# A change to a kernel

A Trainium2 kernel in Tile for eight cores. Each change is traced through the code before it is run; then its result is given, and at the end why.

## The inputs

From the reference program:

~~~python
D_MODEL = 2048
BATCH = 1
SEQ = 256
DEPTH = 1
MLA_HEADS = 8
Q_LORA = 512
KV_LORA = 512
QK_NOPE = 128
QK_ROPE = 64
V_DIM = 128
ROPE_THETA = 10000.0
Q_BLOCK = 128
DIL_HEADS = 8
DIL_DIM = 128
DIL_PATTERNS = ((128, 1), (512, 4), (2048, 16))
DIL_BLOCK = 64
N_BRANCH = 2
D_FF = -(-8 * D_MODEL // (3 * 256)) * 256
RMS_EPS = 1e-6
NEG_INF = -1e30
D_IN = Q_LORA + KV_LORA + QK_ROPE + 3 * DIL_HEADS * DIL_DIM + N_BRANCH * D_MODEL
kernel_name = "hybrid_mla_dilated_gated_encoder"
_drawn_inputs = setup_float32
def setup_float32(seed: int = 0) -> dict:
    key = jax.random.key(0)
    ks = jax.random.split(key, 22)
    def dense(k, fan_in, fan_out):
        return jax.random.normal(k, (DEPTH, fan_in, fan_out), jnp.float32) * fan_in ** -0.5
    def gain(k, n):
        return 1.0 + 0.05 * jax.random.normal(k, (DEPTH, n), jnp.float32)
    return {
        "x": jax.random.normal(ks[0], (BATCH, SEQ, D_MODEL), jnp.float32),
        "g_mix": gain(ks[1], D_MODEL),
        "w_in": dense(ks[2], D_MODEL, D_IN),
        "b_gate": 0.02 * jax.random.normal(ks[3], (DEPTH, N_BRANCH * D_MODEL), jnp.float32),
        "g_cq": gain(ks[4], Q_LORA),
        "w_uq": dense(ks[5], Q_LORA, MLA_HEADS * (QK_NOPE + QK_ROPE)),
        "g_ckv": gain(ks[6], KV_LORA),
        "w_ukv": dense(ks[7], KV_LORA, MLA_HEADS * (QK_NOPE + V_DIM)),
        "g_q_nope": gain(ks[8], QK_NOPE),
        "g_q_rope": gain(ks[9], QK_ROPE),
        "g_k_nope": gain(ks[10], QK_NOPE),
        "g_k_rope": gain(ks[11], QK_ROPE),
        "g_q_dil": gain(ks[12], DIL_DIM),
        "g_k_dil": gain(ks[13], DIL_DIM),
        "w_o_mla": dense(ks[14], MLA_HEADS * V_DIM, D_MODEL),
        "w_o_dil": dense(ks[15], DIL_HEADS * DIL_DIM, D_MODEL),
        "w_o": dense(ks[16], D_MODEL, D_MODEL),
        "g_ffn": gain(ks[17], D_MODEL),
        "w_gate_up": dense(ks[18], D_MODEL, 2 * D_FF),
        "w_down": dense(ks[19], D_FF, D_MODEL),
    }
def setup_float32(seed=0):
    import zlib
    import numpy as np
    out = dict(_drawn_inputs(seed))
    spreads = {}
    factors = {'g_mix': 3.71,
     'b_gate': 8.0,
     'g_cq': 8.0,
     'g_ckv': 8.0,
     'g_q_nope': 8.0,
     'g_q_rope': 8.0,
     'g_k_nope': 8.0,
     'g_k_rope': 8.0,
     'g_q_dil': 8.0,
     'g_k_dil': 8.0,
     'g_ffn': 7.393}
    for name, (base, spread) in spreads.items():
        noise = np.random.default_rng([zlib.crc32(name.encode()), seed]).standard_normal(out[name].shape)
        drawn = base * np.exp(spread * noise) if base else spread * noise
        out[name] = __import__('jax').numpy.asarray(drawn.astype(out[name].dtype))
    for name, factor in factors.items():
        out[name] = (out[name] * factor).astype(out[name].dtype)
    return out
def setup_inputs():
    return {k: jnp.asarray(v).astype(jnp.bfloat16) for k, v in setup_float32(0).items()}
~~~

## The kernel

This version passes the check below.

~~~python
import numpy as np
from concourse import mybir
import concourse.bass as bass
from concourse.libnrt import TRN2_NUM_CORES_PER_NODE
from concourse.replica_groups import get_cc_xor_peer_info
F32 = mybir.dt.float32
F16 = mybir.dt.float16
BF = mybir.dt.bfloat16
ACT = mybir.ActivationFunctionType
ALU = mybir.AluOpType
AX = mybir.AxisListType
EPS = 1e-6
CORES = ("core_a", "core_b", "hbm")
def input_shard_spec():
    col = (None, None, CORES)
    return {
        "w_uq": col,
        "w_ukv": col,
        "w_o_mla": col,
        "w_o_dil": col,
        "w_o": col,
        "w_down": col,
        "g_ffn": (None, CORES),
    }
def _consts():
    inv = (np.float32(10000.0) ** (-np.arange(0, 64, 2, dtype=np.float32) / np.float32(64))).astype(np.float32)
    ang = np.arange(256, dtype=np.float32)[:, None] * inv[None, :]
    cos, sin = np.cos(ang).astype(np.float32), np.sin(ang).astype(np.float32)
    rope = np.concatenate([cos, cos, -sin, sin], axis=1).reshape(2, 128, 128).transpose(1, 0, 2).reshape(128, 256)
    i = np.arange(256)
    d = np.abs(i[:, None] - i[None, :])
    cnt = (d <= 64).astype(np.float64) + (d % 4 == 0) + (d % 16 == 0)
    bias = np.stack([
        np.where(cnt > 0, -(2.0 ** -(h + 1)) * d + np.log(np.maximum(cnt, 1)), -1e30) for h in range(8)
    ]).astype(np.float32)
    return np.eye(128, dtype=np.float16), np.ascontiguousarray(rope), np.ascontiguousarray(bias)
def kernel(tc, ins, outs):
    with tc.manual_schedule(engines={mybir.EngineType.PE, mybir.EngineType.SP, mybir.EngineType.Activation, mybir.EngineType.DVE, mybir.EngineType.Pool}):
        _kernel(tc, ins, outs)
def _kernel(tc, ins, outs):
    nc = tc.nc
    out = outs[0]
    id_np, rope_np, bias_np = _consts()
    id_d = nc.inline_tensor(id_np, name="id_tab")
    rope_d = nc.inline_tensor(rope_np, name="rope_tab")
    bias_d = nc.inline_tensor(bias_np, name="bias_tab")
    PE, V, A, G = nc.tensor, nc.vector, nc.scalar, nc.gpsimd
    with tc.sbuf_pool(name="sb", bufs=1) as sb, tc.psum_pool(name="ps", bufs=1) as pp:
        def ps(bank, shape, dt=F32):
            return pp.tile(shape, dt, name=f"ps{bank}", tag=f"b{bank}")
        SYNC = mybir.DependencyInfo(mybir.DependencyClass.Sync, mybir.DependencyReason.DATA)
        id16 = sb.tile([128, 128], F16, name="id16")
        xt = sb.tile([128, 2, 2048], BF, name="xt", tag="wo")
        xv = ins["x"][0].rearrange("(b p) c -> p b c", p=128)
        nc.sync.dma_start(out=xt[:, 0, :], in_=xv[:, 0, :])
        A.dma_start(out=id16[:], in_=id_d[:, :])
        A.dma_start(out=xt[:, 1, :], in_=xv[:, 1, :])
        vec = sb.tile([16, 128], BF, name="vec")
        vec2 = sb.tile([18, 128], BF, name="vec2")
        rows = lambda n: ins[n][0].rearrange("(a b) -> a b", b=128)
        A.dma_start(out=vec[:], in_=rows("g_mix"))
        pid = nc.sync.partition_id()
        par = V.partition_id() % 2
        own, other = par * 128, (1 - par) * 128
        G.dma_start(out=vec2[0:4, :], in_=rows("g_cq"))
        G.dma_start(out=vec2[4:8, :], in_=rows("g_ckv"))
        for i, n in enumerate(("g_q_dil", "g_k_dil", "g_q_nope", "g_k_nope")):
            G.dma_start(out=vec2[8 + i:9 + i, :], in_=rows(n))
        G.dma_start(out=vec2[12:14, :], in_=rows("g_ffn"))
        grow = sb.tile([1, 128], BF, name="grow")
        G.dma_start(out=grow[:, 0:64], in_=ins["g_q_rope"][0:1, :])
        G.dma_start(out=grow[:, 64:128], in_=ins["g_k_rope"][0:1, :])
        win = ins["w_in"][0].rearrange("(k p) c -> p k c", p=128)
        wc = sb.tile([128, 16, 128], BF, name="wc", tag="wc")
        reg = sb.tile([128, 15360], BF, name="reg")
        wqk = reg[:, 0:4096].rearrange("p (k c) -> p k c", k=8)
        wv = reg[:, 4096:6144].rearrange("p (k c) -> p k c", k=8)
        wg = reg[:, 7168:15360].rearrange("p (k s c) -> p k s c", k=16, s=2)
        wkr = sb.tile([128, 16, 8], BF, name="wkr")
        wuq = sb.tile([128, 4, 192], BF, name="wuq")
        wukv = sb.tile([128, 4, 256], BF, name="wukv")
        bias = sb.tile([128, 2, 256], F32, name="bias", tag="bias")
        rope = sb.tile([128, 2, 128], F32, name="rope")
        wod = sb.tile([128, 8, 256], BF, name="wod")
        woa = sb.tile([128, 8, 256], BF, name="woa", tag="woa")
        xr = sb.tile([128, 2, 256], BF, name="xr")
        wgu0 = sb.tile([128, 16, 2, 320], BF, name="wgu0")
        wgu1 = reg[:, 0:12288].rearrange("p (k s c) -> p k s c", k=16, s=2)
        wdn = sb.tile([128, 8, 5, 256], BF, name="wdn")
        done = []
        W = 4
        def load(out, in_, after=None):
            d = nc.sync.dma_start(out=out, in_=in_)
            if len(done) >= W:
                tc.add_manual_dep(d.ins, done[-W].ins.name, SYNC, reason="queue depth")
            if after is not None:
                tc.add_manual_dep(d.ins, after.ins.name, SYNC, reason="queue order")
            done.append(d)
        def halves(n=2):
            return [slice(h * (16 // n), (h + 1) * (16 // n)) for h in range(n)]
        for ks in halves():
            load(wc[:, ks, :], win[:, ks, bass.ds(pid * 128, 128)])
        bg = ins["b_gate"][0].rearrange("(s c) -> s c", s=2)
        load(vec2[14:18, :], bg[:, bass.ds(pid * 256, 256)].rearrange("s (a b) -> s a b", b=128))
        def load_pair(dst, j, after=None):
            load(dst, win[:, bass.ds(pid % 2 * 8, 8), bass.ds(pid // 2 * 256 + (1088 + 1024 * j), 256)], after)
        def load_g(s, h, after=None):
            load(wg[:, halves()[h], s, :], win[:, halves()[h], bass.ds(pid * 256 + (4160 + 2048 * s), 256)], after)
        for j in range(2):
            load_pair(wqk[:, :, j * 256:(j + 1) * 256], j)
        load(wkr[:], win[:, :, bass.ds(pid * 8 + 1024, 8)])
        load(wuq[:], ins["w_uq"][0].rearrange("(k p) c -> p k c", p=128))
        load(wukv[:], ins["w_ukv"][0].rearrange("(k p) c -> p k c", p=128))
        qkm = sb.tile([128, 4, 256], F16, name="qkm")
        epsc = sb.tile([128, 1], F32, name="epsc")
        ones = sb.tile([128, 128], F32, name="ones")
        onesb = sb.tile([128, 128], BF, name="onesb")
        warm = sb.tile([128, 512], BF, name="warm")
        V.memset(warm[:], 0.0)
        V.memset(epsc[:], EPS)
        V.memset(ones[:], 1.0)
        V.memset(onesb[:], 1.0)
        V.memset(qkm[:], 0.0)
        A.preload_act_table_set("natural_log_exp_and_others")
        idbf = sb.tile([128, 128], BF, name="idbf")
        call = sb.tile([128, 8, 128], F32, name="call")
        call16 = call[:].bitcast(F16)
        callb = call[:].bitcast(BF)
        cst = sb.tile([128, 8, 18], F32, name="cst")
        stall = sb.tile([128, 8, 2], F32, name="stall")
        oall = [sb.tile([128, 8, 256], BF, name=f"oall{i}") for i in range(2)]
        zall = [sb.tile([128, 8, 256], BF, name=f"zall{i}") for i in range(2)]
        h2 = sb.tile([128, 2, 8, 256], BF, name="h2")
        a5 = sb.tile([128, 8, 256], BF, name="a5")
        o2 = sb.tile([64, 8, 256], BF, name="o2")
        rqk = sb.tile([128, 2, 2, 128], F16, name="rqk")
        rv = sb.tile([128, 2, 128], F16, name="rv")
        h2all = [h2[:, i] for i in range(2)]
        aall = [oall[0][:], oall[1][:], zall[0][:], zall[1][:], callb, a5[0:64]]
        outall = [h2[:, i] for i in range(2)]
        stages = [call, cst, stall, *oall, *zall, h2, a5, o2, rqk, rv]
        with tc.collective(replica_groups=[list(range(8))], shared_outs=[d[:] for d in stages], sems=20) as cc:
            nsem = [0]
            def gather(dst, src):
                sem = cc.sems[nsem[0]]
                nsem[0] += 1
                inc = cc.remote_dma_broadcast_einops(dst, src, remote_sem=sem, repeat="R p f -> S p R f")
                cc.wait_inc(sem, inc, acquire=[dst])
            def swap(dst, src):
                sem = cc.sems[nsem[0]]
                nsem[0] += 1
                for arm in tc.SwitchCoreId([mybir.EngineType.Pool], n=TRN2_NUM_CORES_PER_NODE):
                    peer = get_cc_xor_peer_info(arm.logical, 1, node_id_4=arm.node_id_4)
                    cc.remote_dma(dst, src, remote_sem=sem, pid=peer.peer_pid, routing_id=peer.peer_routing_id, dma_engine_mask=peer.peer_dma_mask)
                cc.wait_inc(sem, 16, acquire=[dst])
            def keep_warm(bank, n):
                p = ps(bank, [128, 512])
                for _ in range(n):
                    PE.matmul(p[:], warm[:, 0:128], warm[:], start=True, stop=True)
            keep_warm(6, 10)
            hT = sb.tile([128, 16, 256], F16, name="hT")
            sx = sb.tile([128, 2, 2], F32, name="sx")
            rx = sb.tile([128, 2], F32, name="rx")
            dg = sb.tile([128, 2, 128], F16, name="dg")
            jka = sb.tile([128, 1024], BF, name="jka", tag="jka")
            jkv = sb.tile([128, 1152], BF, name="jkv", tag="jkv")
            def squares(tb, n):
                A.activation(jka[:, 0:n], xt[:, tb, 0:n], ACT.Square, accum_out=sx[:, tb, 0:1])
                V.scalar_tensor_tensor(jkv[:, 0:2048 - n], xt[:, tb, n:2048], 1.0, xt[:, tb, n:2048], ALU.mult, ALU.mult, accum_out=sx[:, tb, 1:2])
            def diag(tb):
                V.scalar_tensor_tensor(rx[:, tb:tb + 1], sx[:, tb, 0:1], 2048 * EPS, sx[:, tb, 1:2], ALU.add, ALU.add)
                A.activation(rx[:, tb:tb + 1], rx[:, tb:tb + 1], ACT.Ln, scale=1.0 / 2048)
                A.activation(rx[:, tb:tb + 1], rx[:, tb:tb + 1], ACT.Exp, scale=-0.5)
                A.mul(dg[:, tb, :], id16[:], rx[:, tb:tb + 1])
            def turn(tb, q, on_v):
                ts = slice(tb * 128, (tb + 1) * 128)
                p_x = ps(tb * 4 + q, [128, 4, 128])
                for j in range(4):
                    k = q * 4 + j
                    PE.matmul(p_x[:, j, :], xt[:, tb, k * 128:(k + 1) * 128], dg[:, tb, :], start=True, stop=True)
                if on_v:
                    V.tensor_tensor(hT[:, q * 4:q * 4 + 4, ts], p_x[:], gm[:, q * 4:q * 4 + 4].unsqueeze(2).broadcast_to([128, 4, 128]), ALU.mult)
                else:
                    for j in range(4):
                        k = q * 4 + j
                        A.mul(hT[:, k, ts], p_x[:, j, :], gm[:, k:k + 1])
            squares(0, 1024)
            diag(0)
            V.tensor_copy(idbf[:], id16[:])
            p_v = ps(7, [128, 16], BF)
            PE.transpose(p_v[:], vec[:], idbf[0:16, 0:16])
            gm = sb.tile([128, 16], F32, name="gm")
            squares(1, 960)
            V.tensor_copy(gm[:], p_v[:])
            diag(1)
            turn(0, 0, True)
            turn(0, 1, False)
            turn(0, 2, True)
            turn(0, 3, False)
            keep_warm(6, 4)
            turn(1, 0, True)
            turn(1, 1, False)
            turn(1, 2, True)
            turn(1, 3, True)
            def hsta(k, tb):
                return hT[:, k, tb * 128:(tb + 1) * 128]
            p_c = ps(0, [128, 256])
            for k in range(16):
                PE.matmul(p_c[:], wc[:, k, :], hT[:, k, :], start=k == 0, stop=k == 15)
            p_s = ps(1, [128, 18])
            p_v2 = ps(7, [128, 18], BF)
            PE.transpose(p_v2[:], vec2[:], idbf[0:18, 0:18])
            vT = sb.tile([128, 18], F32, name="vT")
            p_gr = ps(6, [128, 128])
            PE.matmul(p_gr[:], onesb[0:1, :], grow[:], start=True, stop=True)
            for tb in range(2):
                for k in range(16):
                    PE.matmul(p_s[:, 2 + 8 * tb:10 + 8 * tb], hsta(k, tb), wkr[:, k, :], start=k == 0, stop=k == 15)
            pay = sb.tile([128, 128], F32, name="pay")
            pay16 = pay[:].bitcast(F16)
            csq = sb.tile([128, 256], BF, name="csq")
            hown = sb.tile([128, 8, 256], F16, name="hown")
            V.tensor_copy(hown[:], hT[:, bass.ds(par * 8, 8), :])
            pay_i = V.tensor_copy(pay16, p_c[:])
            gather(call[:], pay[:])
            A.activation(csq[:], pay16, ACT.Square)
            for tb in range(2):
                PE.matmul(p_s[:, tb:tb + 1], csq[:, tb * 128:(tb + 1) * 128], onesb[:, 0:1], start=True, stop=True)
            pst = sb.tile([128, 18], F32, name="pst")
            pi = V.tensor_copy(pst[:], p_s[:])
            gather(cst[:], pst[:])
            V.tensor_copy(vT[:], p_v2[:])
            gr = sb.tile([128, 2, 64], F32, name="gr")
            A.copy(gr[:], p_gr[:].rearrange("p (a b) -> p a b", a=2))
            hb = sb.tile([128, 4], F32, name="hb")
            V.tensor_scalar(hb[:], vT[:, 14:18], 0.5, None, ALU.mult)
            gg = sb.tile([128, 2], F32, name="gg")
            V.tensor_tensor(gg[:], vT[:, 8:12:2], vT[:, 9:12:2], ALU.mult)
            wuq16 = sb.tile([128, 4, 192], F16, name="wuq16")
            wukv16 = sb.tile([128, 4, 256], F16, name="wukv16")
            def fold(k):
                V.tensor_scalar(wuq16[:, k, 0:64], wuq[:, k, 128:192], vT[:, k:k + 1], None, ALU.mult)
                V.tensor_scalar(wuq16[:, k, 64:192], wuq[:, k, 0:128], vT[:, k:k + 1], None, ALU.mult)
                V.tensor_scalar(wukv16[:, k, :], wukv[:, k, :], vT[:, 4 + k:5 + k], None, ALU.mult)
            fold(0)
            p_qk = [ps(2 + tb, [128, 2, 256]) for tb in range(2)]
            p_vd = ps(0, [128, 2, 256])
            pqk = sb.tile([128, 2, 2, 128], F16, name="pqk")
            pv_ = sb.tile([128, 2, 128], F16, name="pv_")
            def mm_qk(tb):
                for k in range(8):
                    PE.matmul(p_qk[tb][:], hown[:, k, tb * 128:(tb + 1) * 128], wqk[:, k, :].rearrange("p (j c) -> p j c", j=2), start=k == 0, stop=k == 7)
            mm_qk(0)
            for k in range(1, 4):
                fold(k)
            mm_qk(1)
            load(rope[:], rope_d[:, :].rearrange("p (b f) -> p b f", b=2), pay_i)
            load_pair(wv[:], 2, pi)
            load_g(0, 0)
            ropeg = sb.tile([128, 4, 128], F32, name="ropeg")
            for i in range(2):
                for lo, hi, g0 in ((0, 64, 0), (64, 96, 32), (96, 128, 0)):
                    G.tensor_tensor(ropeg[:, 2 * i:2 * i + 2, lo:hi], rope[:, :, lo:hi], gr[:, i:i + 1, g0:g0 + hi - lo].broadcast_to([128, 2, hi - lo]), ALU.mult)
            p_m = [ps(4 + tb, [128, 448]) for tb in range(2)]
            for tb in range(2):
                for k in range(4):
                    PE.matmul(p_m[tb][:, 0:192], call16[:, k, tb * 128:(tb + 1) * 128], wuq16[:, k, :], start=k == 0, stop=k == 3)
                for k in range(4):
                    PE.matmul(p_m[tb][:, 192:448], call16[:, 4 + k, tb * 128:(tb + 1) * 128], wukv16[:, k, :], start=k == 0, stop=k == 3)
            for tb in range(2):
                for k in range(8):
                    PE.matmul(p_vd[:, tb, :], hown[:, k, tb * 128:(tb + 1) * 128], wv[:, k, :], start=k == 0, stop=k == 7)
            ms = sb.tile([128, 10], F32, name="ms")
            rm = sb.tile([128, 10], F32, name="rm")
            rn = sb.tile([128, 4, 64], F32, name="rn")
            t1 = sb.tile([128, 4, 64], F32, name="ro1")
            t2 = sb.tile([128, 4, 64], F32, name="ro2")
            vm = sb.tile([128, 2, 128], BF, name="vm")
            sqr = sb.tile([128, 2, 64], F32, name="sqr")
            mc = sb.tile([128, 2, 2], F32, name="mc")
            sqm = sb.tile([128, 2, 320], F32, name="sqm", tag="jka")
            kr = cst[:, :, 2:18].rearrange("p r (b j) -> p b r j", b=2)
            def rope_mix(i):
                ii = slice(i, i + 2)
                V.tensor_tensor(t1[:, ii], rn[:, ii], ropeg[:, ii, 0:64], ALU.mult)
                V.tensor_tensor(t2[:, ii, 0:32], rn[:, ii, 32:64], ropeg[:, ii, 64:96], ALU.mult)
                V.tensor_tensor(t2[:, ii, 32:64], rn[:, ii, 0:32], ropeg[:, ii, 96:128], ALU.mult)
                V.tensor_tensor(qkm[:, ii, 128:192], t1[:, ii], t2[:, ii], ALU.add)
            for tb in range(2):
                A.activation(sqr[:, tb, :].rearrange("p (r j) -> p r j", r=8), kr[:, tb], ACT.Square, scale=64.0 ** -0.5)
            V.tensor_reduce(mc[:], cst[:, :, 0:2].rearrange("p (g r) b -> p g b r", g=2), AX.X, ALU.add)
            V.tensor_reduce(ms[:, 8:10], sqr[:], AX.X, ALU.add)
            A.activation(rm[:, 8:10], ms[:, 8:10], ACT.Ln, bias=epsc[:])
            A.activation(rm[:, 8:10], rm[:, 8:10], ACT.Exp, scale=-0.5)
            mc2 = sb.tile([128, 2, 2], F32, name="mc2")
            V.tensor_scalar(mc2[:], mc[:], 1.0 / 512, EPS, ALU.mult, ALU.add)
            eq = sb.tile([128, 2, 3], F32, name="eq")
            for i, g in enumerate((1, 0, 0)):
                V.tensor_scalar(eq[:, :, i], mc2[:, g, :], EPS, None, ALU.mult)
            V.tensor_copy(ms[:, 6:8], mc2[:, 1, :])
            def m_squares(tb):
                A.activation(sqm[:, tb, 64:320], p_m[tb][:, 64:320], ACT.Square, scale=128.0 ** -0.5)
                A.activation(sqm[:, tb, 0:64], p_m[tb][:, 0:64], ACT.Square, scale=64.0 ** -0.5)
            def m_sums(tb):
                V.tensor_reduce(ms[:, 3 * tb + 1:3 * tb + 3], sqm[:, tb, 64:320].rearrange("p (a b) -> p a b", a=2), AX.X, ALU.add)
                V.tensor_reduce(ms[:, 3 * tb:3 * tb + 1], sqm[:, tb, 0:64], AX.X, ALU.add)
            for tb in range(2):
                pqi = V.tensor_copy(pqk[:, tb], p_qk[tb][:, :, bass.ds(other, 128)])
            swap(rqk[:], pqk[:])
            load_g(0, 1, pqi)
            load(bias[:], bias_d[bass.ds(pid, 1), :, :].rearrange("o (b p) f -> p (o b) f", p=128))
            load_g(1, 0)
            load_g(1, 1)
            load(wod[:], ins["w_o_dil"][0].rearrange("(k p) c -> p k c", p=128))
            load(woa[:], ins["w_o_mla"][0].rearrange("(k p) c -> p k c", p=128))
            gpid = G.partition_id()
            G.tensor_copy(xr[:], xt[:, :, bass.ds(gpid * 256, 256)])
            m_squares(0)
            for tb in range(2):
                V.tensor_scalar(rn[:, 2 + tb, :].rearrange("p (r j) -> p r j", r=8), kr[:, tb], rm[:, 8 + tb:9 + tb], None, ALU.mult)
            rope_mix(2)
            m_sums(0)
            m_squares(1)
            m_sums(1)
            msv = ms[:, 0:6].rearrange("p (b i) -> p b i", b=2)
            V.tensor_tensor(msv[:, :, 0:2], msv[:, :, 0:2], eq[:, :, 1:3], ALU.add)
            V.tensor_tensor(ms[:, 2:6:3], ms[:, 2:6:3], eq[:, :, 0], ALU.add)
            A.activation(rm[:, 0:8], ms[:, 0:8], ACT.Ln)
            A.activation(rm[:, 0:8], rm[:, 0:8], ACT.Exp, scale=-0.5)
            qkd = sb.tile([128, 2, 2, 128], F16, name="qkd")
            kd = sb.tile([128, 2, 128], F16, name="kd")
            vd = sb.tile([128, 2, 128], BF, name="vd")
            md = sb.tile([128, 2, 2], F32, name="md")
            rd = sb.tile([128, 2, 2], F32, name="rd")
            sqd = sb.tile([128, 2, 2, 128], F32, name="sqd", tag="wc")
            rqs = sb.tile([128, 2], F32, name="rqs")
            def d_stats(j):
                for tb in range(2):
                    A.activation(sqd[:, tb, j, :], qkd[:, tb, j, :], ACT.Square, scale=128.0 ** -0.5, accum_out=md[:, j, tb:tb + 1])
                A.activation(rd[:, j, :], md[:, j, :], ACT.Ln, bias=epsc[:])
                A.activation(rd[:, j, :], rd[:, j, :], ACT.Exp, scale=-0.5)
            for tb in range(2):
                V.tensor_tensor(qkd[:, tb], p_qk[tb][:, :, bass.ds(own, 128)], rqk[:, tb], ALU.add)
            d_stats(1)
            V.tensor_scalar(qkm[:, 0, 0:128], p_m[0][:, 64:192], rm[:, 1:2], None, ALU.mult)
            A.mul(qkm[:, 1, 0:128], p_m[1][:, 64:192], rm[:, 4:5])
            V.tensor_scalar(rn[:, 0, :], p_m[0][:, 0:64], rm[:, 0:1], None, ALU.mult)
            for tb in range(2):
                V.tensor_scalar(kd[:, tb, :], qkd[:, tb, 1, :], rd[:, 1, tb:tb + 1], None, ALU.mult)
            V.tensor_scalar(rn[:, 1, :], p_m[1][:, 0:64], rm[:, 3:4], None, ALU.mult)
            for tb in range(2):
                A.mul(qkm[:, 2 + tb, 0:128], p_m[tb][:, 192:320], rm[:, 2 + 3 * tb:3 + 3 * tb])
            V.tensor_copy(pv_[:], p_vd[:, :, bass.ds(other, 128)])
            swap(rv[:], pv_[:])
            vown = sb.tile([128, 2, 128], F16, name="vown")
            V.tensor_copy(vown[:], p_vd[:, :, bass.ds(own, 128)])
            G.tensor_tensor(vd[:], vown[:], rv[:], ALU.add)
            rope_mix(0)
            for tb in range(2):
                A.mul(vm[:, tb, :], p_m[tb][:, 320:448], rm[:, 6 + tb:7 + tb])
            d_stats(0)
            gt = sb.tile([128, 2, 2, 256], F32, name="gt")
            gorder = [(0, 0), (0, 1), (1, 0), (1, 1)]
            p_gt = {}
            def gate(i, lo, hi):
                s, ct = gorder[i]
                if lo == 0:
                    p_gt[i] = ps((1, 0, 2)[i], [128, 256])
                for k in range(lo, hi):
                    PE.matmul(p_gt[i][:], wg[:, k, s, ct * 128:(ct + 1) * 128], hT[:, k, :], start=k == 0, stop=k == 15)
            def gate_out(i, func):
                s, ct = gorder[i]
                A.activation(gt[:, s, ct, :], p_gt[i][:], func, scale=0.5, bias=hb[:, 2 * s + ct:2 * s + ct + 1])
            p_mt = [ps(7, [128, 2, 256], F16), ps(6, [128, 2, 256], F16)]
            def mtr(i, h):
                for tb in range(2):
                    PE.transpose(p_mt[h][:, i, tb * 128:(tb + 1) * 128], qkm[:, 2 * i + tb, h * 128:(h + 1) * 128], id16[:])
            mT = sb.tile([128, 2, 2, 256], F16, name="mT")
            prm = sb.tile([128, 2, 256], F16, name="prm")
            prd = sb.tile([128, 2, 256], F16, name="prd")
            td = sb.tile([128, 2, 256], F32, name="td", tag="jkv")
            sm = sb.tile([128, 4, 4], F32, name="sm")
            scm = 192.0 ** -0.5
            gate(0, 0, 10)
            p_dt = ps(2, [128, 2, 256], F16)
            for tb in range(2):
                PE.transpose(p_dt[:, 0, tb * 128:(tb + 1) * 128], qkd[:, tb, 0, :], id16[:])
            for tb in range(2):
                PE.transpose(p_dt[:, 1, tb * 128:(tb + 1) * 128], kd[:, tb, :], id16[:])
            dT = sb.tile([128, 2, 256], F16, name="dT")
            V.tensor_scalar(dT[:, 0, :], p_dt[:, 0, :], gg[:, 0:1], None, ALU.mult)
            V.tensor_copy(dT[:, 1, :], p_dt[:, 1, :])
            V.tensor_scalar(rqs[:], rd[:, 0, :], 128.0 ** -0.5, None, ALU.mult)
            gate(0, 10, 16)
            mtr(0, 0)
            mtr(1, 0)
            gate(1, 0, 4)
            mtr(0, 1)
            mtr(1, 1)
            p_sd = ps(3, [128, 2, 256])
            for qb in range(2):
                PE.matmul(p_sd[:, qb, :], dT[:, 0, qb * 128:(qb + 1) * 128], dT[:, 1, :], start=True, stop=True)
            A.mul(mT[:, 0, 0, :], p_mt[0][:, 0, :], gg[:, 1:2])
            A.copy(mT[:, 0, 1, :], p_mt[0][:, 1, :])
            V.tensor_copy(mT[:, 1, :, :], p_mt[1][:])
            for qb in range(2):
                V.scalar_tensor_tensor(td[:, qb, :], p_sd[:, qb, :], rqs[:, qb:qb + 1], bias[:, qb, :], ALU.mult, ALU.add)
                V.tensor_reduce(sm[:, 1, 2 + qb:3 + qb], td[:, qb, :], AX.X, ALU.max, negate=True)
                A.activation(prd[:, qb, :], td[:, qb, :], ACT.Exp, bias=sm[:, 1, 2 + qb:3 + qb], accum_out=sm[:, 2, 2 + qb:3 + qb])
            gate(1, 4, 8)
            p_ms = [ps(4 + qb, [128, 256]) for qb in range(2)]
            for qb in range(2):
                for h in range(2):
                    PE.matmul(p_ms[qb][:], mT[:, h, 0, qb * 128:(qb + 1) * 128], mT[:, h, 1, :], start=h == 0, stop=h == 1)
            def m_softmax(qb):
                V.tensor_reduce(sm[:, 0, qb:qb + 1], p_ms[qb][:], AX.X, ALU.max)
                V.tensor_scalar(sm[:, 1, qb:qb + 1], sm[:, 0, qb:qb + 1], -scm, None, ALU.mult)
                A.activation(prm[:, qb, :], p_ms[qb][:], ACT.Exp, bias=sm[:, 1, qb:qb + 1], scale=scm, accum_out=sm[:, 2, qb:qb + 1])
            m_softmax(0)
            V.reciprocal(sm[:, 3, 2:4], sm[:, 2, 2:4])
            for qb in range(2):
                V.tensor_scalar(prd[:, qb, :], prd[:, qb, :], sm[:, 3, 2 + qb:3 + qb], None, ALU.mult)
            m_softmax(1)
            def ptr(pr, banks, name, eng):
                pT = sb.tile([128, 2, 256], F16, name=f"pT_{name}")
                for kb in range(2):
                    p_pt = ps(banks[kb], [128, 256], F16)
                    for qb in range(2):
                        PE.transpose(p_pt[:, qb * 128:(qb + 1) * 128], pr[:, qb, kb * 128:(kb + 1) * 128], id16[:])
                    if eng == "a":
                        A.copy(pT[:, kb, :], p_pt[:])
                    else:
                        V.tensor_copy(pT[:, kb, :], p_pt[:])
                return pT
            def pv(pT, v, bank, dst, eng):
                p_o = ps(bank, [128, 256])
                for kb in range(2):
                    PE.matmul(p_o[:], v[:, kb, :], pT[:, kb, :], start=kb == 0, stop=kb == 1)
                return A.copy(dst, p_o[:]) if eng == "a" else V.tensor_copy(dst, p_o[:])
            oa = sb.tile([128, 256], BF, name="oa")
            ob = sb.tile([128, 256], BF, name="ob")
            gate(1, 8, 16)
            gate(2, 0, 8)
            pTd = ptr(prd, (3, 7), "d", "v")
            gate(2, 8, 11)
            obi = pv(pTd, vd, 6, ob[:], "a")
            gather(oall[1][:], ob[:])
            V.reciprocal(sm[:, 3, 0:2], sm[:, 2, 0:2])
            for qb in range(2):
                V.tensor_scalar(prm[:, qb, :], prm[:, qb, :], sm[:, 3, qb:qb + 1], None, ALU.mult)
            A.preload_act_table_set("exp_and_others")
            gate(2, 11, 13)
            pTm = ptr(prm, (4, 5), "m", "v")
            gate(2, 13, 16)
            oai = pv(pTm, vm, 7, oa[:], "v")
            gather(oall[0][:], oa[:])
            gate_out(0, ACT.Tanh)
            gate_out(1, ACT.Tanh)
            gate_out(2, ACT.Tanh)
            p_xr = ps(3, [128, 2, 256], BF)
            for ct in range(2):
                for tb in range(2):
                    PE.transpose(p_xr[:, ct, tb * 128:(tb + 1) * 128], xr[:, tb, ct * 128:(ct + 1) * 128], idbf[:])
            xT = sb.tile([128, 2, 256], F32, name="xT")
            A.copy(xT[:], p_xr[:])
            wo = sb.tile([128, 16, 256], BF, name="wo", tag="wo")
            wo_d = ins["w_o"][0].rearrange("(k p) c -> p k c", p=128)
            for ks in halves():
                load(wo[:, ks, :], wo_d[:, ks, :])
            wgu_d = ins["w_gate_up"][0].rearrange("(k p) c -> p k c", p=128)
            CH = [slice(4 * c, 4 * c + 4) for c in range(4)]
            def load_gu0(c, s, after):
                load(wgu0[:, CH[c], s, :], wgu_d[:, CH[c], bass.ds(pid * 704 + 5632 * s, 320)], after)
            def load_gu1(c, after):
                for s in range(2):
                    load(wgu1[:, CH[c], s, :], wgu_d[:, CH[c], bass.ds(pid * 704 + (320 + 5632 * s), 384)], after)
            T = [slice(0, 128), slice(128, 256)]
            xTg = sb.tile([128, 2, 256], F32, name="xTg")
            gfh = sb.tile([128, 2], F32, name="gfh")
            V.tensor_scalar(gfh[:], vT[:, 12:14], 0.5, None, ALU.mult)
            for ct in range(2):
                V.tensor_scalar(xTg[:, ct, :], xT[:, ct, :], vT[:, 12 + ct:13 + ct], None, ALU.mult)
            zi = {}
            def gate3(tb):
                p = ps((5, 1)[tb], [128, 256])
                for k in range(16):
                    PE.matmul(p[:, T[tb]], wg[:, k, 1, 128:256], hT[:, k, T[tb]], start=k == 0, stop=k == 15)
                A.activation(gt[:, 1, 1, T[tb]], p[:, T[tb]], ACT.Tanh, scale=0.5, bias=hb[:, 3:4])
            def y_z(tb):
                p = ps(6 + tb, [128, 2, 128])
                for ct in range(2):
                    for h in range(8):
                        PE.matmul(p[:, ct, :], wod[:, h, ct * 128:(ct + 1) * 128], oall[1][:, h, T[tb]], start=h == 0, stop=h == 7)
                zb = sb.tile([128, 2, 128], F32, name=f"zb{tb}", tag="tmp", bufs=6)
                V.scalar_tensor_tensor(zb[:], gt[:, 1, :, T[tb]], 1.0, p[:], ALU.add, ALU.mult)
                za = sb.tile([128, 2, 128], F32, name=f"za{tb}", tag="tmp", bufs=6)
                z = sb.tile([128, 2, 128], BF, name=f"z{tb}")
                for ct in range(2):
                    p = ps(((4, 3), (0, 5))[tb][ct], [128, 128])
                    for h in range(8):
                        PE.matmul(p[:], woa[:, h, ct * 128:(ct + 1) * 128], oall[0][:, h, T[tb]], start=h == 0, stop=h == 7)
                    V.scalar_tensor_tensor(za[:, ct, :], gt[:, 0, ct, T[tb]], 1.0, p[:], ALU.add, ALU.mult)
                    zi[tb] = V.tensor_tensor(z[:, ct, :], za[:, ct, :], zb[:, ct, :], ALU.add)
                gather(zall[tb][:], z[:].rearrange("p c t -> p (c t)"))
            load_gu0(0, 0, oai)
            load_gu0(0, 1, oai)
            gate3(0)
            y_z(0)
            load_gu0(1, 0, zi[0])
            gate3(1)
            y_z(1)
            x1 = sb.tile([128, 2, 256], F32, name="x1", tag="bias")
            x1q = sb.tile([128, 2, 256], BF, name="x1q", tag="jkv")
            p_st = ps(1, [128, 2])
            p_w = {}
            hgi = {}
            def w_o(tb):
                hg = sb.tile([128, 2, 128], BF, name=f"hg{tb}")
                for ct in range(2):
                    p = p_w[tb, ct] = ps(((2, 4), (3, 0))[tb][ct], [128, 128])
                    for k in range(16):
                        PE.matmul(p[:], wo[:, k, ct * 128:(ct + 1) * 128], zall[tb][:, k // 2, T[k % 2]], start=k == 0, stop=k == 15)
                    hgi[tb] = V.scalar_tensor_tensor(hg[:, ct, :], p[:], gfh[:, ct:ct + 1], xTg[:, ct, T[tb]], ALU.mult, ALU.add)
                gather(h2all[tb], hg[:].rearrange("p c t -> p (c t)"))
            w_o(0)
            load_gu0(1, 1, zi[1])
            load_gu0(2, 0, hgi[0])
            w_o(1)
            load_gu0(2, 1, hgi[1])
            for g in range(2):
                load_gu0(3, g, hgi[1])
            for tb in range(2):
                for ct in range(2):
                    V.scalar_tensor_tensor(x1[:, ct, T[tb]], p_w[tb, ct][:], 0.5, xT[:, ct, T[tb]], ALU.mult, ALU.add)
                A.activation(x1q[:, :, T[tb]], x1[:, :, T[tb]], ACT.Square)
            st = sb.tile([128, 2], F32, name="st")
            def stats():
                for tb in range(2):
                    for ct in range(2):
                        PE.matmul(p_st[:, tb:tb + 1], x1q[:, ct, T[tb]], onesb[:, 0:1], start=ct == 0, stop=ct == 1)
                sti = V.tensor_copy(st[:], p_st[:])
                gather(stall[:], st[:])
                for c in range(4):
                    load_gu1(c, sti)
            def gu_mm(p, w, c, tb=None):
                for k in range(4 * c, 4 * c + 4):
                    if tb is None:
                        PE.matmul(p[:].rearrange("p (b t) -> p b t", b=2), w(k), h2[:, :, k // 2, T[k % 2]], start=k == 0, stop=k == 15)
                    else:
                        PE.matmul(p[:, T[tb]], w(k), h2[:, tb, k // 2, T[k % 2]], start=k == 0 and tb == 0, stop=False)
            def w0(i, s):
                return lambda k: wgu0[:, k, s, i * 128:(i + 1) * 128]
            def w1(i, s):
                return lambda k: wgu1[:, k, s, i * 128:(i + 1) * 128]
            pt = [ps(b, [128, 256]) for b in (5, 6, 7, 4)]
            def first(c, tb=None):
                for j in (0, 2, 1, 3):
                    gu_mm(pt[j], w0(j // 2, j % 2), c, tb)
            first(0, 0)
            first(1, 0)
            stats()
            first(0, 1)
            first(1, 1)
            first(2)
            first(3)
            ss = sb.tile([128, 2], F32, name="ss")
            V.tensor_reduce(ss[:], stall[:].rearrange("p r b -> p b r"), AX.X, ALU.add)
            ss2 = sb.tile([128, 2], F32, name="ss2")
            V.tensor_scalar(ss2[:], ss[:], 1.0 / 2048, EPS, ALU.mult, ALU.add)
            rs = sb.tile([128, 2], F32, name="rs")
            seed = sb.tile([128, 2], mybir.dt.int32, name="seed")
            y2 = sb.tile([128, 2], F32, name="y2")
            V.tensor_scalar(seed[:], ss2[:].bitcast(mybir.dt.int32), 1, None, ALU.arith_shift_right)
            V.tensor_scalar(rs[:].bitcast(mybir.dt.int32), seed[:], -1, 0x5F3759DF, ALU.mult, ALU.add)
            for _ in range(4):
                V.tensor_tensor(y2[:], rs[:], rs[:], ALU.mult)
                V.scalar_tensor_tensor(y2[:], ss2[:], -0.5, y2[:], ALU.mult, ALU.mult)
                V.scalar_tensor_tensor(rs[:], y2[:], 1.5, rs[:], ALU.add, ALU.mult)
            rb = sb.tile([128, 2, 2, 128], BF, name="rb")
            for tb in range(2):
                V.tensor_scalar(rb[:, 0, tb, :], ones[:], rs[:, tb:tb + 1], None, ALU.mult)
                V.scalar_tensor_tensor(rb[:, 1, tb, :], ones[:], rs[:, tb:tb + 1], rb[:, 0, tb, :], ALU.mult, ALU.subtract)
            wdn2 = sb.tile([128, 4, 256], BF, name="wdn2", tag="wc")
            wgu5 = sb.tile([128, 16, 128], BF, name="wgu5", tag="woa")
            for h in range(4):
                for s in range(2):
                    G.tensor_copy(wgu5[:, h * 4:(h + 1) * 4, s * 64:(s + 1) * 64], wgu0[:, h * 4:(h + 1) * 4, s, 256:320])
            FF = [0, 128, 320, 448, 576]
            wdn_d = ins["w_down"][0].rearrange("(r f) c -> f r c", r=8)
            for i in (0, 1, 5, 2, 3, 4):
                if i < 5:
                    load(wdn[:, :, i, :], wdn_d[FF[i]:FF[i] + 128])
                else:
                    for e in range(2):
                        load(wdn2[64 * e:64 * e + 64], wdn_d[256:320, e::2])
            def act_piece(i, gp, up, n):
                vv = sb.tile([128, 256], F32, name=f"vv{i}", tag="tmp", bufs=6)
                th = sb.tile([128, 256], F32, name=f"th{i}", tag="tmp", bufs=6)
                uu = sb.tile([128, 256], F32, name=f"uu{i}", tag="tmp", bufs=6)
                ac = sb.tile([n, 256], BF, name=f"ac{i}")
                V.tensor_tensor(vv[0:n, :], gp, R[0:n, :], ALU.mult)
                A.activation(th[0:n, :], vv[0:n, :], ACT.Tanh, scale=0.5)
                V.tensor_tensor(uu[0:n, :], up, R[0:n, :] if n == 128 else R[64:128, :], ALU.mult)
                V.scalar_tensor_tensor(th[0:n, :], th[0:n, :], 1.0, vv[0:n, :], ALU.add, ALU.mult)
                V.tensor_tensor(ac[:], th[0:n, :], uu[0:n, :], ALU.mult)
                gather(aall[i], ac[:])
            pm = ps(3, [128, 256])
            for c in range(4):
                gu_mm(pm, lambda k: wgu5[:, k, :], c)
            p_R = ps(1, [128, 256])
            for tb in range(2):
                for j in range(2):
                    PE.matmul(p_R[:, tb * 128:(tb + 1) * 128], rb[:, j, tb, :], idbf[:], start=j == 0, stop=j == 1)
            R = sb.tile([128, 256], F32, name="R")
            A.copy(R[:], p_R[:])
            for i in range(2):
                act_piece(i, pt[2 * i][:], pt[2 * i + 1][:], 128)
            act_piece(5, pm[0:64, :], pm[64:128, :], 64)
            pt = [ps(b, [128, 256]) for b in (0, 1, 2, 5, 6, 4)]
            for c in range(4):
                for j in range(6):
                    gu_mm(pt[j], w1(j // 2, j % 2), c)
            for i in range(3):
                act_piece(2 + i, pt[2 * i][:], pt[2 * i + 1][:], 128)
            G.tensor_copy(a5[64:128, 0::2, :], a5[0:64, 1::2, :])
            SEG = [(0, 128), (128, 64), (192, 64)]
            DB = [(7, 3), (0, 1), (2, 5)]
            p_d = {}
            def down(g, pieces):
                t0, n = SEG[g]
                for i in pieces:
                    w, a = (wdn[:, :, i, :], aall[i]) if i < 5 else (wdn2[:], a5[:, 0::2, :])
                    for ct in range(2):
                        if i == 0:
                            p_d[g, ct] = ps(DB[g][ct], [128, n])
                        last = 4 if i == 5 else 8
                        for r in range(last):
                            PE.matmul(p_d[g, ct][:], w[:, r, ct * 128:(ct + 1) * 128], a[:, r, t0:t0 + n], start=i == 0 and r == 0, stop=i == 4 and r == 7)
            foT = {}
            def add_x(g):
                t0, n = SEG[g]
                foT[g] = sb.tile([128, 2, n], BF, name=f"foT{g}")
                for ct in range(2):
                    V.scalar_tensor_tensor(foT[g][:, ct, :], p_d[g, ct][:], 0.5, x1[:, ct, t0:t0 + n], ALU.mult, ALU.add)
            def emit(g, dst):
                t0, n = SEG[g]
                p = ps((6, 4, 6)[g], [n, 256], BF)
                for ct in range(2):
                    PE.transpose(p[:, ct * 128:(ct + 1) * 128], foT[g][:, ct, :], idbf[:])
                fo = sb.tile([n, 256], BF, name=f"fo{g}")
                f = V.tensor_copy(fo[:], p[:])
                gather(dst, fo[:])
                return f
            def store(eng, g, src, lo, hi, after=None):
                t0 = SEG[g][0]
                d = eng.dma_start(out=out[0, t0 + lo:t0 + hi, :], in_=src[lo:hi].rearrange("p r f -> p (r f)"))
                if after is not None:
                    tc.add_manual_dep(d.ins, after.ins.name, SYNC, reason="queue order")
            for g in range(3):
                down(g, (0, 1))
            down(0, (5, 2, 3, 4))
            add_x(0)
            down(1, (5, 2))
            emit(0, h2[:, 0])
            store(nc.sync, 0, h2[:, 0], 0, 64)
            down(1, (3, 4))
            add_x(1)
            down(2, (5, 2))
            emit(1, h2[0:64, 1])
            down(2, (3, 4))
            add_x(2)
            last = emit(2, o2[:])
            store(nc.sync, 0, h2[:, 0], 64, 128, last)
            store(A, 1, h2[0:64, 1], 0, 64, last)
            store(nc.sync, 2, o2[:], 0, 32)
            store(A, 2, o2[:], 32, 64)
~~~

## The check

Each version is built for the chip and then run in the instruction-level simulator with its race detector on. The run must end, and the outputs must be finite and agree with the reference within bounds. A version can fail by a data race, a semaphore race, a deadlock, NaN or inf, wrong values, a read of memory that it has not written, or a refusal by the build. The simulator fills memory that was never written with NaN and refuses most reads of bytes that still belong to an earlier tile. Tile gives a tile its slot at its first write; tiles of one tag take their slots in the order in which the code first writes them, while other ready work may be reordered; a deadlock over slots is found when the kernel is built.

## Change 1, to the kernel above

~~~diff
--- before.py
+++ after.py
@@ -26,9 +26,8 @@
     inv = (np.float32(10000.0) ** (-np.arange(0, 64, 2, dtype=np.float32) / np.float32(64))).astype(np.float32)
     ang = np.arange(256, dtype=np.float32)[:, None] * inv[None, :]
     cos, sin = np.cos(ang).astype(np.float32), np.sin(ang).astype(np.float32)
-    rope = np.concatenate([cos, cos, -sin, sin], axis=1).reshape(2, 128, 128).transpose(1, 0, 2).reshape(128, 256)
-    i = np.arange(256)
-    d = np.abs(i[:, None] - i[None, :])
+    rope = np.concatenate([cos, cos, -sin, sin], axis=1).reshape(2, 128, 128).transpose(1, 0, 2).reshape(128, 256).astype(np.float16)
+    d = np.abs(np.arange(128)[:, None] - np.arange(384)[None, :] + 128)
     cnt = (d <= 64).astype(np.float64) + (d % 4 == 0) + (d % 16 == 0)
     bias = np.stack([
         np.where(cnt > 0, -(2.0 ** -(h + 1)) * d + np.log(np.maximum(cnt, 1)), -1e30) for h in range(8)
@@ -79,8 +78,8 @@
         wkr = sb.tile([128, 16, 8], BF, name="wkr")
         wuq = sb.tile([128, 4, 192], BF, name="wuq")
         wukv = sb.tile([128, 4, 256], BF, name="wukv")
-        bias = sb.tile([128, 2, 256], F32, name="bias", tag="bias")
-        rope = sb.tile([128, 2, 128], F32, name="rope")
+        bias = sb.tile([128, 384], F32, name="bias")
+        rope = sb.tile([128, 2, 128], F16, name="rope")
         wod = sb.tile([128, 8, 256], BF, name="wod")
         woa = sb.tile([128, 8, 256], BF, name="woa", tag="woa")
         xr = sb.tile([128, 2, 256], BF, name="xr")
@@ -106,11 +105,10 @@
             load(dst, win[:, bass.ds(pid % 2 * 8, 8), bass.ds(pid // 2 * 256 + (1088 + 1024 * j), 256)], after)
         def load_g(s, h, after=None):
             load(wg[:, halves()[h], s, :], win[:, halves()[h], bass.ds(pid * 256 + (4160 + 2048 * s), 256)], after)
-        for j in range(2):
-            load_pair(wqk[:, :, j * 256:(j + 1) * 256], j)
+        load_pair(wqk[:, :, 0:256], 0)
         load(wkr[:], win[:, :, bass.ds(pid * 8 + 1024, 8)])
+        load_pair(wqk[:, :, 256:512], 1)
         load(wuq[:], ins["w_uq"][0].rearrange("(k p) c -> p k c", p=128))
-        load(wukv[:], ins["w_ukv"][0].rearrange("(k p) c -> p k c", p=128))
         qkm = sb.tile([128, 4, 256], F16, name="qkm")
         epsc = sb.tile([128, 1], F32, name="epsc")
         ones = sb.tile([128, 128], F32, name="ones")
@@ -205,8 +203,10 @@
             def hsta(k, tb):
                 return hT[:, k, tb * 128:(tb + 1) * 128]
             p_c = ps(0, [128, 256])
-            for k in range(16):
-                PE.matmul(p_c[:], wc[:, k, :], hT[:, k, :], start=k == 0, stop=k == 15)
+            arrive = [(0, 0), (0, 2), (0, 1), (1, 0), (1, 2), (0, 3), (1, 3), (1, 1)]
+            for i, (tb, q) in enumerate(arrive):
+                for k in range(4 * q, 4 * q + 4):
+                    PE.matmul(p_c[:, tb * 128:(tb + 1) * 128], wc[:, k, :], hsta(k, tb), start=i == 0 and k == 4 * q, stop=i == 7 and k == 4 * q + 3)
             p_s = ps(1, [128, 18])
             p_v2 = ps(7, [128, 18], BF)
             PE.transpose(p_v2[:], vec2[:], idbf[0:18, 0:18])
@@ -247,13 +247,15 @@
             p_vd = ps(0, [128, 2, 256])
             pqk = sb.tile([128, 2, 2, 128], F16, name="pqk")
             pv_ = sb.tile([128, 2, 128], F16, name="pv_")
-            def mm_qk(tb):
-                for k in range(8):
-                    PE.matmul(p_qk[tb][:], hown[:, k, tb * 128:(tb + 1) * 128], wqk[:, k, :].rearrange("p (j c) -> p j c", j=2), start=k == 0, stop=k == 7)
+            def mm_qk(j):
+                for tb in range(2):
+                    for k in range(8):
+                        PE.matmul(p_qk[tb][:, j, :], hown[:, k, tb * 128:(tb + 1) * 128], wqk[:, k, j * 256:(j + 1) * 256], start=j == 0 and k == 0, stop=j == 1 and k == 7)
             mm_qk(0)
             for k in range(1, 4):
                 fold(k)
             mm_qk(1)
+            load(wukv[:], ins["w_ukv"][0].rearrange("(k p) c -> p k c", p=128), pay_i)
             load(rope[:], rope_d[:, :].rearrange("p (b f) -> p b f", b=2), pay_i)
             load_pair(wv[:], 2, pi)
             load_g(0, 0)
@@ -308,7 +310,7 @@
                 pqi = V.tensor_copy(pqk[:, tb], p_qk[tb][:, :, bass.ds(other, 128)])
             swap(rqk[:], pqk[:])
             load_g(0, 1, pqi)
-            load(bias[:], bias_d[bass.ds(pid, 1), :, :].rearrange("o (b p) f -> p (o b) f", p=128))
+            load(bias[:], bias_d[bass.ds(pid, 1), :, :].rearrange("o p f -> p (o f)"))
             load_g(1, 0)
             load_g(1, 1)
             load(wod[:], ins["w_o_dil"][0].rearrange("(k p) c -> p k c", p=128))
@@ -404,7 +406,7 @@
             A.copy(mT[:, 0, 1, :], p_mt[0][:, 1, :])
             V.tensor_copy(mT[:, 1, :, :], p_mt[1][:])
             for qb in range(2):
-                V.scalar_tensor_tensor(td[:, qb, :], p_sd[:, qb, :], rqs[:, qb:qb + 1], bias[:, qb, :], ALU.mult, ALU.add)
+                V.scalar_tensor_tensor(td[:, qb, :], p_sd[:, qb, :], rqs[:, qb:qb + 1], bias[:, 128 - 128 * qb:384 - 128 * qb], ALU.mult, ALU.add)
                 V.tensor_reduce(sm[:, 1, 2 + qb:3 + qb], td[:, qb, :], AX.X, ALU.max, negate=True)
                 A.activation(prd[:, qb, :], td[:, qb, :], ACT.Exp, bias=sm[:, 1, 2 + qb:3 + qb], accum_out=sm[:, 2, 2 + qb:3 + qb])
             gate(1, 4, 8)
@@ -502,14 +504,23 @@
                     V.scalar_tensor_tensor(za[:, ct, :], gt[:, 0, ct, T[tb]], 1.0, p[:], ALU.add, ALU.mult)
                     zi[tb] = V.tensor_tensor(z[:, ct, :], za[:, ct, :], zb[:, ct, :], ALU.add)
                 gather(zall[tb][:], z[:].rearrange("p c t -> p (c t)"))
+            wdn2 = sb.tile([128, 4, 256], BF, name="wdn2", tag="wc")
+            FF = [0, 128, 320, 448, 576]
+            wdn_d = ins["w_down"][0].rearrange("(r f) c -> f r c", r=8)
+            def load_dn(i, parts, after=None):
+                for r in parts:
+                    load(wdn[:, r, i, :], wdn_d[FF[i]:FF[i] + 128, r], after)
             load_gu0(0, 0, oai)
             load_gu0(0, 1, oai)
+            for e in range(2):
+                load(wdn2[64 * e:64 * e + 64], wdn_d[256:320, e::2], oai)
             gate3(0)
             y_z(0)
             load_gu0(1, 0, zi[0])
+            load_dn(0, (slice(0, 4),), zi[0])
             gate3(1)
             y_z(1)
-            x1 = sb.tile([128, 2, 256], F32, name="x1", tag="bias")
+            x1 = sb.tile([128, 2, 256], F32, name="x1")
             x1q = sb.tile([128, 2, 256], BF, name="x1q", tag="jkv")
             p_st = ps(1, [128, 2])
             p_w = {}
@@ -580,19 +591,12 @@
             for tb in range(2):
                 V.tensor_scalar(rb[:, 0, tb, :], ones[:], rs[:, tb:tb + 1], None, ALU.mult)
                 V.scalar_tensor_tensor(rb[:, 1, tb, :], ones[:], rs[:, tb:tb + 1], rb[:, 0, tb, :], ALU.mult, ALU.subtract)
-            wdn2 = sb.tile([128, 4, 256], BF, name="wdn2", tag="wc")
             wgu5 = sb.tile([128, 16, 128], BF, name="wgu5", tag="woa")
             for h in range(4):
                 for s in range(2):
                     G.tensor_copy(wgu5[:, h * 4:(h + 1) * 4, s * 64:(s + 1) * 64], wgu0[:, h * 4:(h + 1) * 4, s, 256:320])
-            FF = [0, 128, 320, 448, 576]
-            wdn_d = ins["w_down"][0].rearrange("(r f) c -> f r c", r=8)
-            for i in (0, 1, 5, 2, 3, 4):
-                if i < 5:
-                    load(wdn[:, :, i, :], wdn_d[FF[i]:FF[i] + 128])
-                else:
-                    for e in range(2):
-                        load(wdn2[64 * e:64 * e + 64], wdn_d[256:320, e::2])
+            for i in range(5):
+                load_dn(i, (slice(4, 8),) if i == 0 else (slice(0, 8),))
             def act_piece(i, gp, up, n):
                 vv = sb.tile([128, 256], F32, name=f"vv{i}", tag="tmp", bufs=6)
                 th = sb.tile([128, 256], F32, name=f"th{i}", tag="tmp", bufs=6)
@@ -607,12 +611,13 @@
             pm = ps(3, [128, 256])
             for c in range(4):
                 gu_mm(pm, lambda k: wgu5[:, k, :], c)
-            p_R = ps(1, [128, 256])
-            for tb in range(2):
-                for j in range(2):
-                    PE.matmul(p_R[:, tb * 128:(tb + 1) * 128], rb[:, j, tb, :], idbf[:], start=j == 0, stop=j == 1)
-            R = sb.tile([128, 256], F32, name="R")
-            A.copy(R[:], p_R[:])
+                if c == 2:
+                    p_R = ps(1, [128, 256])
+                    for tb in range(2):
+                        for j in range(2):
+                            PE.matmul(p_R[:, tb * 128:(tb + 1) * 128], rb[:, j, tb, :], idbf[:], start=j == 0, stop=j == 1)
+                    R = sb.tile([128, 256], F32, name="R")
+                    A.copy(R[:], p_R[:])
             for i in range(2):
                 act_piece(i, pt[2 * i][:], pt[2 * i + 1][:], 128)
             act_piece(5, pm[0:64, :], pm[64:128, :], 64)
~~~

### Trace

1. Hunks in order.
 - `_consts`: `rope` becomes float16; `bias` becomes [8,128,384].
 - Tiles: `bias` [128,384] F32 loses tag "bias"; `rope` becomes F16.
 - Early loads: `wqk` in two halves around `wkr`; the `wukv` load is removed.
 - `p_c`: bank 0, 32 matmuls in `arrive` order, one start.
 - `mm_qk(j)`: loops tb inside, banks 2 and 3; a `wukv` load now stands after `mm_qk(1)` with `pay_i`.
 - `bias` load and its use in `td`.
 - `wdn2`, `FF`, `wdn_d` and `load_dn` move up; `wdn2` (tag "wc") and half of `wdn` piece 0 load earlier.
 - `x1` loses tag "bias".
 - The late `w_down` loop shrinks.
 - `p_R` and `R` move inside the `pm` loop at c == 2.

2. Bias table. The new `d` is |i − j + 128| for i in 0..127 and j in 0..383. For qb = 0 the slice is 128:384, so j = 128 + t and d = |i − t|. For qb = 1 the slice is 0:256, so j = t and d = |i + 128 − t|, which is the distance for query row 128 + i. Both slices are 256 wide, as `td[:, qb, :]` is. The load `bias_d[bass.ds(pid, 1), :, :].rearrange("o p f -> p (o f)")` gives [128,384], F32 to F32. Values and shapes agree.

3. Rope in F16. Does the SP queue get a cast, which the Trainium skill's DMA page reserves for GpSimd? `rope_np` is float16, `rope_d` takes its dtype, and the tile is F16: no cast. `G.tensor_tensor(ropeg..., rope..., gr...)` reads SBUF only and writes F32. Rounding of cos and sin is near 2^-11, small beside the bf16 inputs.

4. `p_c` order. `arrive` names (0,0),(0,2),(0,1),(1,0),(1,2),(0,3),(1,3),(1,1): all eight pairs once, so every k from 0 to 15 meets each tb. First trip: tb 0, k 0, columns 0:128, start true. Trip i = 3: tb 1, k 0, columns 128:256, start false. Does that add to stale transposed data left by `turn(0, 0)`? The PSUM page of the Trainium skill says that a starting matmul clears the bits over the whole 2 KiB bank in its quadrants; the first trip wrote 128 partitions, so columns 128:256 have clear bits and are overwritten. Last trip: tb 1, k 7, stop. The sums are complete.

5. `mm_qk`. For j = 0, tb 0 starts bank 2 and tb 1 starts bank 3, each writing columns 0:256. For j = 1, columns 256:512 are met first at k = 0 without start; their bits are clear since the j = 0 start, so that matmul overwrites and k = 1..7 add. The weight slice `wqk[:, k, j * 256:(j + 1) * 256]` is what `load_pair(wqk[:, :, 0:256], 0)` and `load_pair(wqk[:, :, 256:512], 1)` fill, both issued before use. Sound.

6. The `wukv` load. Who reads `wukv`, and where do those reads stand? The only reader is in `fold`: `V.tensor_scalar(wukv16[:, k, :], wukv[:, k, :], vT[:, 4 + k:5 + k], None, ALU.mult)`. The calls in code order are `fold(0)`, then `mm_qk(0)`, then `for k in range(1, 4): fold(k)`, then `mm_qk(1)`. Only after that comes `load(wukv[:], ins["w_ukv"][0]..., pay_i)`. The earlier load after `wuq` has been deleted, and no other line writes `wukv`.
 Trip k = 0 reads `wukv[:, 0, :]` with no writer before it; trip k = 2 reads `wukv[:, 2, :]`; trip k = 3 reads the last slab. All four precede the sole writer.
 Could dependency tracking place the load first? The tracker follows the order in which the code makes accesses: at each `fold` no write exists, so no read-after-write edge can be drawn. The later load then sees these reads as earlier accesses, which makes it a write after reads, ordered behind them. Its `pay_i` dependency says nothing about `fold`. So on every schedule that keeps this order, Vector reads bytes nothing has written. In the simulator these are NaN or a refused read; carried on, `wukv16` would poison `p_m[tb][:, 192:448]`, the K and V of the latent branch. A slot is also only given at first write, so the read precedes even the slot.

7. `wdn2` early. Tag "wc" is first written in the order `wc`, `sqd`, `wdn2`. `sqd` is written by `d_stats(1)` and `d_stats(0)`, both before the new load, and its writes end on Scalar before `oai` matters, with no dependence on the SP loads behind it. No cycle appears. The halves e = 0, 1 fill partitions 0:64 and 64:128 from `wdn_d[256:320, e::2]`, as before.

8. `load_dn`. Piece 0 gets r 0..3 after `zi[0]`, then `slice(4, 8)` later; pieces 1 to 4 get `slice(0, 8)`. Every slab that `down` reads has a writer earlier in the code. `zi[0]` exists once `y_z(0)` has run, and nothing V needs for it lies behind this load on SP: `wod` and `woa` were issued earlier.

9. `p_R` at c == 2. It takes bank 1 after `p_st`, whose last reader is `sti`, and `rb` is computed on Vector earlier in the code. `pm` is in bank 3, so its open group is untouched by the starts in bank 1. `R` is bound before the first `act_piece`.

10. Space. Growth: `bias` 2048 to 1536, `rope` 1024 to 512, and `x1` adds 2048, so +1024 bytes net. The large slots are `reg` 30720, `wgu0` and `wdn` 20480 each, five of 8192 (`wo`, `oall`, `zall`, `h2`, `hT`), and `tmp` 6144. Adding every named tile with its tags merged and padded to 32 bytes gives about 211584, against about 212,800 (about 208 KiB), which leaves about 1,200 bytes. Hidden builder constants are not printed, but on the printed tiles it fits.

11. Weighing. The arithmetic of bias, accumulation order and loads holds. One fault is certain and comes early: `fold` reads `wukv` before its only load in code order. It should be reported first as a read of unwritten memory; the weaker alternatives are NaN noticed downstream or a refusal while building over the read of an unwritten tile. The thin space margin is a distant second.

Verdict before the run: it reads memory that it has not written, or goes out of bounds (chance of passing: 3 in 100).

### Result

The version read memory that it had not written, or went out of bounds.

~~~text
concourse.bass_interp.WorkerFailure: Worker process crashed during simulation: 1 (exit code 1), 2 (exit code 1), 3 (exit code 1), 4 (exit code 1), 5 (exit code 1), 6 (exit code 1), 7 (exit code 1), 8 (exit code 1)
Worker 1 raised RuntimeError: Attempt to read data for sbuf tensor wukv_128 (id: 15) accessed memory that's uninitialized
(The other workers' errors are in this exception's `raised`, and on stderr.)
~~~

## Trying a fix

Step 6 of the trace found this fault. The tensor in the message, `wukv_128`, is the `wukv` tile, which `fold(0)` reads before its only load. The repair puts that load ahead of `fold(0)`; `pay_i` already exists there, so the late place on the queue stays.

~~~diff
--- before.py
+++ after.py
@@ -243,4 +243,5 @@
                 V.tensor_scalar(wuq16[:, k, 64:192], wuq[:, k, 0:128], vT[:, k:k + 1], None, ALU.mult)
                 V.tensor_scalar(wukv16[:, k, :], wukv[:, k, :], vT[:, 4 + k:5 + k], None, ALU.mult)
+            load(wukv[:], ins["w_ukv"][0].rearrange("(k p) c -> p k c", p=128), pay_i)
             fold(0)
             p_qk = [ps(2 + tb, [128, 2, 256]) for tb in range(2)]
@@ -256,5 +257,4 @@
                 fold(k)
             mm_qk(1)
-            load(wukv[:], ins["w_ukv"][0].rearrange("(k p) c -> p k c", p=128), pay_i)
             load(rope[:], rope_d[:, :].rearrange("p (b f) -> p b f", b=2), pay_i)
             load_pair(wv[:], 2, pi)
~~~

All four folds now follow the write and wait for it. The load waits for `pay_i`, which Vector issues before `fold(0)`, so no cycle arises. No other load stands between the two places, so the SP order and the queue-depth pairs are unchanged, and no tile is added to the 211584 bytes. What remains is a hidden fault in the later hunks: the reordered accumulation in `p_c` and `p_qk`, F16 `rope`, or `wdn2` on tag "wc". Their arithmetic holds on recounting. Chance of passing: 92 in 100.

The patched version passed the check.

The pass confirms that the moved load closes the fault, and it ran the change's other hunks together, none alone; the patched version was not run on a chip. The patch cures the fault: each `fold` now waits for data that it needs. Vector's later work stands behind that wait. The other place to mend is `fold` itself: its `wukv16` line could move behind the late load, ahead of the `p_m` matmuls.

## Why change 1 failed

The rule, from the code and the check: a tile's bytes must be written by an instruction earlier in the code than a Vector instruction that reads them, as `fold` does here. The load after the `wuq` load, which the change deleted, had protected these lines.

A chip would be harmed (not run): Vector would scale leftover SBUF bytes into `wukv16`, which feeds the latent keys and values. Nothing in the code fills those bytes otherwise.

The trace in hindsight. Step 6 decided it, and its order of reads and load holds. One detail in step 10 is inexact: `oall` and `zall` are each two tiles of 4096 bytes and `tmp` is six buffers of 1024, not single slots of 8192 and 6144, which leaves the sum unchanged. That sum recounts to 211584 bytes, about 1,200 under the limit of about 212,800. The failing version had already reached the simulator, so the build accepted the space; the patched version has the same tiles. Its pass supports the closings of steps 2 to 5 and 7 to 9 as far as the simulator reaches, since those hunks are unchanged there. The trace named no second fault, and none showed.

To carry over. When a change moves a load later in the code, list every reader of its tile, loop trips included, and check that the new place still precedes the first. A dependency such as `pay_i` on the load says nothing about its readers.
